# A change to a kernel

A Trainium2 kernel in raw Bass. Each change is traced through the code before it is run; then its result is given, and at the end why.

## The inputs

From the reference program:

~~~python
D_MODEL = 1024
BATCH = 1
SEQ = 1024
DEPTH = 1
DEC_BATCH = 8
DEC_SEQ = 4
PAST_LEN = 8192
PAGE_SIZE = 128
H_A = 4
HD_A = 128
D_A = H_A * HD_A
CONV_W = 4
GDN_CHUNK = 64
H_B = 4
DH_B = 64
D_B = H_B * DH_B
SGU_CHUNK = 128
H_C = 4
N_C = 64
D_C = H_C * N_C
RANK_W = 64
RANK_A = 64
RANK_G = 128
D_MIX = D_A + D_B + D_C
AB_SPLITS = (D_A, D_A, D_A, D_A, H_A, H_A, D_B, D_B)
C_SPLITS = (D_C, D_C, D_C, RANK_W, RANK_A, RANK_G)
C_OFF = sum(AB_SPLITS)
N_C_IN = sum(C_SPLITS)
N_IN = C_OFF + N_C_IN
N_GROUPS = 4
EXPERTS_PER_GROUP = 4
N_EXPERTS = N_GROUPS * EXPERTS_PER_GROUP
TOP_K_IN_GROUP = 2
D_FF_E = 512
NORM_EPS = 1e-6
LN_EPS = 1e-5
GN_EPS = 64e-5
kernel_name = "hymba_style_gdn_sgu_rwkv7_hmoe_step"
~~~

The reference program's inputs, by name, type and shape:

~~~text
x_prompt: float32 [1, 1024, 1024]
x_sample: float32 [8, 4, 1024]
state_gdn: float32 [1, 8, 4, 128, 128]
state_gdn_conv: float32 [1, 8, 3, 1536]
state_rwkv: float32 [1, 8, 4, 64, 64]
state_rwkv_shift: float32 [1, 8, 1024]
norm_mix: float32 [1, 1024]
norm_ffn: float32 [1, 1024]
norm_final: float32 [1024]
w_in: float32 [1, 1024, 3592]
gdn_conv_w: float32 [1, 4, 1536]
gdn_a_log: float32 [1, 4]
gdn_dt_bias: float32 [1, 4]
gdn_norm_w: float32 [1, 128]
sgu_ln_w: float32 [1, 256]
sgu_ln_b: float32 [1, 256]
sgu_w: float32 [1, 4, 128, 128]
sgu_b: float32 [1, 4, 128]
rwkv_mu: float32 [1, 1024]
rwkv_w0: float32 [1, 256]
rwkv_w_up: float32 [1, 64, 256]
rwkv_a0: float32 [1, 256]
rwkv_a_up: float32 [1, 64, 256]
rwkv_g_up: float32 [1, 128, 256]
rwkv_k_k: float32 [1, 256]
rwkv_k_a: float32 [1, 256]
rwkv_r_k: float32 [1, 4, 64]
rwkv_ln_w: float32 [1, 256]
rwkv_ln_b: float32 [1, 256]
w_out: float32 [1, 1024, 1024]
router_group_w: float32 [1, 1024, 4]
router_group_b: float32 [1, 4]
router_expert_w: float32 [1, 1024, 16]
router_expert_b: float32 [1, 16]
expert_w_gate: float32 [1, 16, 1024, 512]
expert_w_up: float32 [1, 16, 1024, 512]
expert_w_down: float32 [1, 16, 512, 1024]
~~~

## The kernel

This version passes the check below. Parts that the changes do not touch are left out, as marked.

~~~python
from contextlib import ExitStack
import math
import numpy as np
import concourse.bass as bass
from concourse import mybir
ds = bass.ds
F32 = mybir.dt.float32
U32 = mybir.dt.uint32
I32 = mybir.dt.int32
ALU = mybir.AluOpType
ACT = mybir.ActivationFunctionType
AX_X = mybir.AxisListType.X
P = 128
D = 1024
KD = D // P
SEQ = 1024
NT = SEQ // P
NB, TB = 8, 4
NS = NB * TB
NTOK = SEQ + NS
NEXT = NTOK + NB
TILES = NT + 1
CH = 352
H = 4
# ... lines 25 to 43 left out
NROWS = _at
# ... lines 45 to 53 left out
ROWS_SLOT, SLOTS, RING = 32, 96, 4
RESIDUAL_AT, ROUTE_SIZE = 2496, 448
SPARE = ROWS_SLOT * RING
ROUNDS = (SLOTS + 1) // RING + 1
TABLE = ROUNDS * RING + RING
ROUND = 1.5 * 2.0 ** 23
NE, NG, EPG, FF = 16, 4, 4, 512
# ... lines 61 to 67 left out
    def sb(self, name, *shape, dt=F32):
        return self.stack.enter_context(self.nc.sbuf_tensor(name, list(shape), dt))
def bc(ap, axis, n):
    u = ap.unsqueeze(axis)
    shape = list(u.shape)
    shape[axis] = n
    return u.to_broadcast(shape)
# ... lines 75 to 86 left out
BLOCKS = [slice(32 * b, 32 * b + 32) for b in range(4)]
def make_masks(pool, m, s):
# ... lines 89 to 94 left out
    def sel(view, pattern, base, chm, op=ALU.is_ge, fill=0.0):
# ... lines 96 to 129 left out
def build(nc, A, O, debug=None):
    with ExitStack() as root:
# ... lines 132 to 135 left out
        ps = root.enter_context(nc.psum_tensor("ps", [P, 8, 512], F32))
        C = Ctx(nc, root)
        m = Names()
        m.ident, m.ones, m.causal, m.blk64 = (C.sb(n, P, P) for n in ("ident", "ones", "causal", "blk64"))
        m.rw, m.lev = C.sb("rw_mask", P, 2, P), C.sb("lev_mask", P, 2, P)
        m.id32, m.after32 = C.sb("ident_blocks", P, 32), C.sb("minus_after_blocks", P, 32)
        m.causal4, m.rw4, m.blk4, m.seq4 = C.sb("causal4", NS, NS), C.sb("rw4_mask", NS, 2, NS), C.sb("blk4", NS, NS), C.sb("seq4", NS, NB)
        m.reset4 = C.sb("reset4", P, NS)
        vecs = C.sb("vecs", P, NROWS)
        m.omka = C.sb("one_minus_ka", P, 2)
# ... lines 146 to 153 left out
        Q = Ctx(nc, persist)
# ... lines 155 to 160 left out
        def vec(name, i=0, n=1):
            a = ROWS[name][0] + i
            return vecs[:, a:a + n]
        pre = [Q.sb(f"pre_{u}", P, 3 + SEQ + NB * (3 + TB)) for u in range(2)]
        kk = [pre[c][:, 0:NTOK] for c in range(2)]
        def place(name, off, *shape):
# ... lines 167 to 170 left out
        LATE = 14592
# ... lines 172 to 177 left out
        hT = place("hT", 4032, P, KD, NEXT)
        wbuf = [place(f"w_in_{u}", 12544 + 1024 * u, P, KD, P) for u in range(2)]
        wg = place("w_gate_cols", LATE, P, KD, 32)
        cst = place("conv_state_T", LATE + 256, P, 12, NB * 3)
# ... lines 182 to 207 left out
        at = {b: n for n, b in enumerate(order)}
# ... lines 209 to 245 left out
        early = sems("pre_", "zz z s w x0 out final".split())
        prompt_sems = Names(**{n: nc.alloc_semaphore(name="tp_" + n) for n in PROMPT_SEMS})
        prompt = prompt_stage(place, LATE, x_first, nc, A, O, prompt_sems, s, at["z3"] + 1, early, ps, m, g, gc_rows, near_inv)
        with nc.Block() as block:
            @block.sync
            def _(sp):
# ... lines 252 to 277 left out
                for dst, src in (
# ... lines 279 to 285 left out
                    sp.dma_start(dst, src).then_inc(s.small, 16)
# ... lines 287 to 370 left out
            def _(pe):
                def scaled_tile(i):
                    n, b = rows(i), 4 + 2 * (i % 2)
                    pe.wait_ge(s.dg, i + 1)
                    if i >= 2:
                        pe.wait_ge(s.hT, i - 1)
                    for k in range(KD):
                        last = pe.matmul(ps[:, b + k // 4, (k % 4) * P:(k % 4) * P + n], x[i][0:n, k * P:k * P + P], dg[i % 2][0:n, 0:n],
                                         start=True, stop=True)
                    last.then_inc(s.xT, 1)
# ... lines 381 to 436 left out
                scaled_tile(0)
                pe.wait_ge(s.rows, 16)
                pe.transpose(ps[:, 3, 0:KD], rowtab[0:KD], m.ident[0:KD, 0:KD]).then_inc(s.setupT, 1)
                for i in range(1, 4):
                    scaled_tile(i)
                begin("v0")
                pe.wait_ge(s.hT, 3)
                chunk("v0", 0)
                for i in range(4, 7):
# ... lines 446 to 453 stand in the diff
                for b in range(12):
                    pe.transpose(ps[:, 3, 24 * b:24 * b + 24], cs_in[:, b * P:b * P + P], m.ident[0:24, 0:24])
# ... lines 456 to 461 stand in the diff
                columns("v1")
# ... lines 463 to 480 left out
                def gate_columns():
                    pe.wait_ge(s.small, 16 * 11)
                    pe.wait_ge(s.vout, 3)
                    for k in range(KD):
                        for c in range(4):
                            pe.matmul(ps[NS * c:NS * c + NS, 6, 0:256], wg[:, k, :], hT[:, k, 256 * c:256 * c + 256], start=(k == 0), stop=(k == KD - 1))
# ... lines 487 to 494 left out
                def log_decay_sums():
# ... lines 496 to 500 left out
                    pe.matmul(ps[:, 6, 448:480], m.ones[0:NS, :], gsel[:].rearrange("p b h -> p (b h)"), start=True, stop=True).then_inc(s.gate_pe, 1)
# ... lines 502 to 521 left out
                def part(n, *cs):
                    def parts():
                        if n == 0 and cs[0] == 0:
                            pe.wait_ge(s.gate_act, GATE_ACT["rows"])
                        if n == 3 and cs[0] == 0:
                            pe.wait_ge(s.near_read, 1)
                        for c in cs:
                            norm_chunk(n, c)
                    return parts
                def near_grams_a():
                    pe.wait_ge(s.nrm_done, 4)
                    pe.wait_ge(s.nrm_ln, 3 * 3)
                    for t in range(NT):
                        for h in range(H):
                            n = ((t % 4) * H + h) * 32
                            for b, r in enumerate(BLOCKS):
# ... lines 538 to 540 left out
                def near_grams_c(e):
                    def go():
# ... lines 543 to 545 left out
                        for h in range(H):
                            q, n = slice(64 * (h % 2), 64 * (h % 2) + 64), (2 * e + h // 2) * 32
                            for r in BLOCKS:
# ... lines 549 to 555 stand in the diff
                         ("c4", 2): [near_grams_c(4), near_grams_c(5)], ("c5", 0): [near_grams_c(6), near_grams_c(7)]}
                block("c2")
                block("c3")
# ... lines 559 to 590 left out
            def _(act):
# ... lines 592 to 601 left out
                def out(b, dst, f, bias=0.0):
                    act.wait_ge(s.pj, at[b] + 1)
                    act.activation(dst.rearrange("p (a n) -> p a n", n=CH), pbank(b)[:, :, 0:CH], f, bias=bias).then_inc(s.ev, 1)
                def out_conv(j):
                    b, u = f"q{j}", j % 2
                    act.wait_ge(s.pj, at[b] + 1)
                    if j == 0:
                        act.wait_ge(s.vec, 1)
# ... lines 610 to 638 left out
                def norm_logs(n, *cs):
                    dst = acc[n] if n < 2 else rs
                    if n == 3:
                        act.wait_ge(s.nrm_done, 9)
                    for c in cs:
                        act.wait_ge(s.nrm, 3 * n + c + 1)
                        act.activation(dst[:, c * CH:c * CH + CH], ps[:, 6 + (n + c) % 2, 0:CH], ACT.Ln, bias=L2_EPS).then_inc(s.nrm_ln, 1)
                def norm_exp(n):
                    dst = acc[n] if n < 2 else rs
                    act.drain()
                    act.activation(dst, dst, ACT.Exp, scale=-0.5).then_inc(s.rs, 1)
# ... lines 650 to 696 left out
                act.drain()
                act.wait_ge(s.decay, 1)
# ... lines 699 to 707 stand in the diff
                act.wait_ge(s.pj, at["tails"] + 1)
                act.activation(tails_rows.rearrange("p (a n) -> p a n", n=512), pbank("tails")[0:27], ACT.Copy).then_inc(s.ev, 1)
                norm_logs(2, 0, 1, 2)
# ... lines 711 to 713 left out
                norm_logs(3, 0, 1, 2)
# ... lines 715 to 721 left out
                for j in range(2):
                    out(f"l{j}", lw[:, j, :], ACT.Sigmoid, vec("rwkv_w0", j))
                for j in range(2):
                    out(f"l{2 + j}", bb[:, j, :], ACT.Sigmoid, vec("rwkv_a0", j))
# ... lines 726 to 750 left out
            def _(dve):
                for u in range(2):
                    dve.memset(pre[u][:, 0:3], 0.0)
                dve.memset(st4[:], 1.0)
                dve.drain()
                dve.sem_inc(s.vec, 1)
# ... lines 757 to 762 left out
                def channels(i):
                    n, b = rows(i), 4 + 2 * (i % 2)
                    dve.wait_ge(s.xT, i + 1)
                    dve.tensor_tensor(hT[:, :, tokens(i):tokens(i) + n], ps[:, b:b + 2, :].rearrange("p a (k n) -> p (a k) n", n=P)[:, :, 0:n],
                                      bc(vec("norm_mix", 0, KD), 2, n), ALU.mult).then_inc(s.hT, 1)
                dve.wait_ge(s.ident, 1)
                diagonal(0)
                dve.wait_ge(s.setupT, 1)
                dve.tensor_copy(vecs[:, 0:KD], ps[:, 3, 0:KD]).then_inc(s.vec, 1)
                dve.drain()
                for i in range(TILES):
# ... lines 774 to 787 stand in the diff
                def last_tokens(half):
                    dve.wait_ge(s.shT, half + 1)
# ... lines 790 to 796 left out
                def centre(i):
                    t0, k, n = batches[i]
                    src = ps[0:n, 6:8, :].rearrange("p a (h d) -> p (a h) d", d=HC)[:, 0:k * H, :]
                    mu, var, c3, s3 = stat(i, 0), stat(i, 1), of_batch(i, vc), of_batch(i, sqv)
# ... lines 801 to 805 left out
                    dve.tensor_tensor(c3, src, bc(mu, 2, HC), ALU.subtract).then_inc(s.vc, 1)
                    dve.drain()
                    dve.tensor_tensor(s3, c3, c3, ALU.mult)
                    dve.drain()
                    dve.tensor_reduce(var, s3, AX_X, ALU.add).then_inc(s.var, 1)
                def scale(i):
                    t0, k, n = batches[i]
                    c3 = of_batch(i, vc)
                    c2 = vc[0:n, t0:t0 + k].rearrange("p t h d -> p t (h d)")
# ... lines 815 to 819 left out
                    dve.tensor_tensor(c2, c2, bc(lnwb[0:n, 1, :], 1, k), ALU.add).then_inc(s.vn, 1)
                def gate(i):
# ... lines 822 to 824 left out
                    for c in range(2):
                        o = tmp.rearrange("p t h d -> p (t h d)")[:, c * 512:c * 512 + k * n]
                        src = ps[:, 6:8, :].rearrange("p a (j c n) -> p (a j) c n", j=2, c=2)[:, 0:k, c, 0:n]
                        dst = ub[:, c, tokens(t0):tokens(t0) + k * n]
# ... lines 829 to 869 left out
                def removal_key(c):
                    dve.drain()
                    dve.tensor_scalar(kk[c], cb[:, 2 + c, :], vec("rwkv_k_k", c), None, ALU.mult).then_inc(s.kr, 1)
# ... lines 873 to 908 left out
                def near_a():
# ... lines 910 to 917 left out
                    dve.tensor_tensor(LcA[:], LcA[:], bc(m.id32[:], 1, NT * H), ALU.add).then_inc(s.near_rows, 1)
                def near_c():
# ... lines 920 to 924 left out
                    dve.tensor_tensor(LcC[:], LcC[:], bc(m.id32[:], 1, NT * H), ALU.add).then_inc(s.near_rows, 1)
# ... lines 926 to 989 left out
                for c in range(2):
                    dve.scalar_tensor_tensor(kc_part, bb[:, c, :], vec("rwkv_k_a", c), cb[:, 2 + c, :], ALU.mult, ALU.mult)
                    dve.drain()
                    dve.scalar_tensor_tensor(cb[:, 2 + c, :], cb[:, 2 + c, :], m.omka[:, c:c + 1], kc_part, ALU.mult, ALU.add).then_inc(s.kc, 1)
# ... lines 994 to 1026 left out
        nc.clear_and_free_semaphores(list(prompt_sems.values()) + list(s.values()))
        nc.all_engine_barrier()
# ... lines 1029 to 1035 stand in the diff
        moe_sems = sems("e_", MOE_SEMS)
        output_stage(nc, A, O, sems("o_", TAIL_SEMS), early, moe_sems, ps, m, g, x_first, route, h2_rows, sum_rows, gc_sample)
        experts(nc, A, O, moe_sems, sems("f_", FIN_SEMS), ps, m, g, route, h2_rows, sum_rows)
# ... lines 1039 to 1043 left out
def prompt_stage(place, late, x_first, nc, A, O, s, pr, z3, early, ps, m, g, gc_rows, near_inv):
    at_end = [0]
    def sb(name, *shape):
        at_end[0] += math.prod(shape[1:]) + 7 & ~7
        return place("p_" + name, at_end[0] - (math.prod(shape[1:]) + 7 & ~7), *shape)
# ... lines 1049 to 1055 left out
    S, XA, vnew = sb("S", P, H, P), sb("XA", P, H, P), sb("vnew", P, H, P)
# ... lines 1057 to 1069 left out
    gq, at, KR = [gq0, gq1], [at0, at1], [KR0, KR1]
# ... lines 1071 to 1077 left out
    two = lambda a: a.rearrange("p (c n) -> p c n", c=2)
# ... lines 1079 to 1083 left out
    def pool_tiles(pool):
# ... lines 1085 to 1126 left out
        for t in range(-1, NT):
# ... lines 1128 to 1148 left out
            if t >= 0:
                pool.tensor_tensor(rk[:], g.cb[:, 0:2, cols(t)], g.cb[:, 2:4, cols(t)], ALU.mult)
                pool.drain()
                pool.tensor_tensor(rk[:], rk[:], bc(g.vec("rwkv_r_k", 0, 2), 2, P), ALU.mult).then_inc(s.bon, 1)
# ... lines 1153 to 1172 left out
    def pe_tiles(pe, columns_z3):
# ... lines 1174 to 1179 left out
        for t in range(-1, NT):
# ... lines 1181 to 1291 left out
            def norm_sum():
                pe.wait_ge(s.sqo, now)
                pe.wait_ge(s.Sup, now)
                pe.matmul(ps[:, 4, :], m.ones[:], flat(sq[:]), start=True, stop=True).then_inc(s.osum, 1)
# ... lines 1296 to 1505 left out
    def dve_tiles(dve):
# ... lines 1507 to 1520 left out
        for t in range(-1, NT):
# ... lines 1522 to 1566 left out
            def gated():
                dve.wait_ge(s.sqo, now)
                dve.scalar_tensor_tensor(g.zg[:, :, cols(t)], bank(6), g.vec("gdn_norm_w"), g.zg[:, :, cols(t)], ALU.mult, ALU.mult).then_inc(s.og, 1)
# ... lines 1570 to 1617 left out
    def sp_tiles(sp):
# ... lines 1619 to 1641 left out
        sp.dma_start(x_first[:], A["x_prompt"][0, 0:P]).then_inc(early.x0, 16)
# ... lines 1643 to 1662 left out
    S = [g.qkv[:, 8 + h, 0:SEQ].rearrange("p (b v) -> p b v", b=NB) for h in range(H)]
# ... lines 1664 to 1671 left out
def output_stage(nc, A, O, s, pre, moe_sems, ps, m, g, x_first, route, h2_rows, sum_rows, gc_sample):
    wo = g.qkv[:, 0:KD, 0:D]
    S, zin, Z = sample_views(g)
# ... lines 1675 to 1685 left out
    with ExitStack() as st:
        T = Ctx(nc, st)
        kbm, pairs_of = T.sb("s_k_windows", P, H, 36 * NB), T.sb("pairs_of_choices", P, 2 * TILES, ROWS_SLOT)
        wr = T.sb("w_router", P, KD, 32)
        T.sb("up_to_residual", P, RESIDUAL_AT - ROUTE_SIZE - H * 36 * NB - 2 * TILES * ROWS_SLOT - KD * 32)
        xy = T.sb("residual", P, NT, D)
        T.sb("under_residual_first", P, D)
        ssq = T.sb("ffn_ssq", P, TILES, 2)
        part = T.sb("logit_parts", P, P)
# ... lines 1695 to 1699 left out
        place = T.sb("r_place", P, 2, TILES, NG + NE)
        before_t = T.sb("r_chosen_before", P, TILES - 1, NE)
        valid = route.valid
        strict = T.sb("strictly_before", P, P)
        iota = T.sb("iota_row", P, P)
        sel = T.sb("choice_onehot", P, 2, TILES, NE)
        sel2 = T.sb("choice_product", P, 2, TILES, NE)
        sels = T.sb("chosen", P, TILES, NE)
        rank = T.sb("rank", P, TILES, NE)
# ... lines 1709 to 1716 left out
        Aid = g.ub[:].rearrange("p a n -> p (a n)")[:, 2 * TILES * ROWS_SLOT:6 * TILES * ROWS_SLOT].rearrange("p (a n) -> p a n", n=2 * ROWS_SLOT)
        den = T.sb("r_choice_den", P, TILES)
        Arow, Bcol = row_choice_views(g)
# ... lines 1720 to 1724 left out
        kdec, Xs, vnew, on, sj = (wide(a) for a in range(5))
# ... lines 1726 to 1729 left out
        LB, at, atq, gct = (g.cb[:, 2, 896 + a * NS:928 + a * NS] for a in range(4))
# ... lines 1731 to 1737 left out
        q = [slice(NS * h, NS * h + NS) for h in range(H)]
        r = [slice(64 * (h % 2), 64 * (h % 2) + 64) for h in range(H)]
# ... lines 1740 to 1744 left out
            return ps[:, (4 if i == LAST else 2) + a, :].rearrange("p (k n) -> p k n", n=P)
        logit_bank = lambda i: 7 if i == LAST else 2
# ... lines 1747 to 1754 stand in the diff
            def _(sp):
                sp.dma_start(gch, gc_sample.partition_broadcast(P)).then_inc(s.gql, 16)
                for h in range(H):
                    sp.dma_start(gct[q[h], :], gc_sample[h, :].partition_broadcast(NS)).then_inc(s.gql, 16)
                sp.dma_start(xy[:, 1, :], A["x_prompt"][0, P:2 * P]).then_inc(s.x0, 16)
                sp.dma_start(wr[:, :, 0:NG], A["router_group_w"][0].rearrange("(k p) c -> p k c", p=P)).then_inc(s.wr, 16)
                sp.dma_start(wr[:, :, NG:NG + NE], A["router_expert_w"][0].rearrange("(k p) c -> p k c", p=P)).then_inc(s.wr, 16)
                sp.dma_start(rb[:, 0:NG], A["router_group_b"][0].partition_broadcast(P)).then_inc(s.wr, 16)
                sp.dma_start(rb[:, NG:NG + NE], A["router_expert_b"][0].partition_broadcast(P)).then_inc(s.wr, 16)
                sp.wait_ge(pre.final, 16 * 3)
# ... lines 1765 to 1770 left out
                for i in range(6):
                    out_rows(i)
                    if i == 0:
                        sp.wait_ge(s.zeros, 1)
                        for spare_of in (h2_rows, sum_rows):
                            sp.dma_start(spare_of[NTOK:NTOK + SPARE, :].rearrange("(r p) d -> p r d", p=ROWS_SLOT),
# ... lines 1777 to 1794 left out
                sp.wait_ge(s.xo, 16 * (TILES + 2))
            @block.gpsimd
# ... lines 1797 to 1803 stand in the diff
                pool.tensor_tensor(ax[:], ac[:], g.lw[:, :, sm], ALU.subtract).then_inc(s.aex, 1)
                pool.memset(kbm[:], 0.0)
# ... lines 1806 to 1818 left out
                pool.tensor_tensor(windows(kbm[:]), by_seq(g.qkv[:, 4:8, sm]), by_seq(egn), ALU.mult)
# ... lines 1820 to 1830 left out
                pool.wait_ge(s.zadd, 1)
                for h in range(H):
# ... lines 1833 to 1838 stand in the diff
                    pool.tensor_tensor(Aid[:, of_c, 0:ROWS_SLOT], Arow[:, of_c], behind[:], ALU.mult).then_inc(s.id, 1)
            @block.tensor
            def _(pe):
                def project(i, half, ks=range(KD)):
                    n = rows(i)
                    if i >= 1 and ks[0] == 0:
                        pe.wait_ge(s.x2, 2 * (i - 1) + half + 1)
                    for k in ks:
                        last = pe.matmul(ps[0:n, half, :], mix[k][:, where(i)], wo[:, k, half * 512:half * 512 + 512], start=(k == 0), stop=(k == KD - 1))
                    if ks[-1] == KD - 1:
                        last.then_inc(s.out, 1)
                def transposes(i, halves=(0, 1)):
# ... lines 1851 to 1853 left out
                    elif i >= 1:
                        pe.wait_ge(s.hT, i)
# ... lines 1856 to 1861 left out
                def router(i, halves=(0, 1)):
# ... lines 1863 to 1865 left out
                    for a in halves:
                        if i == LAST and a == 1:
                            pe.wait_ge(s.hTd, 1)
                        else:
                            pe.wait_ge(s.hT, i + 1)
                        for k in range(4 * a, 4 * a + 4):
                            last = pe.matmul(ps[BLOCKS[k % 4], logit_bank(i), 32:32 + n], wr[:, k, :], h2T[u][:, k, 0:n], start=a == 0, stop=a == 1)
                    if halves[-1] == 1:
                        last.then_inc(s.lp, 1)
                def logits(i):
                    n = rows(i)
                    pe.wait_ge(s.lpc, i + 1)
                    pe.matmul(ps[0:n, logit_bank(i), 0:W], part[:, 0:n], m.id32[:, 0:W], start=True, stop=True).then_inc(s.lg, 1)
                def project_around(i, middle):
                    project(i, 1, range(4))
                    middle()
                    project(i, 1, range(4, KD))
                def both(dst, w, cols, start=False, stop=False):
                    for c in range(2):
                        last = pe.matmul(dst, w, sel[:, c, cols].rearrange("p t e -> p (t e)"), start=start and c == 0, stop=stop and c == 1)
                    return last
                def ranks_first():
# ... lines 1888 to 1905 stand in the diff
                        for j in range(2):
# ... lines 1907 to 1909 left out
                def masks_by_head():
                    pe.wait_ge(s.i4, 1)
                    pe.wait_ge(s.zc, 1)
                    e = i4[0:NS].rearrange("p h n -> p (h n)")
# ... lines 1914 to 1955 left out
                def residuals():
                    pe.wait_ge(s.kqd, 1)
                    pe.wait_ge(pre.s, 16 * H)
# ... lines 1959 to 2023 left out
                def state_out():
                    pe.wait_ge(s.zdec, 1)
                    for b in range(NB):
                        for j in range(2):
                            a = 2 * b + j
# ... lines 2029 to 2037 stand in the diff
                transposes(0)
                level_y()
                project(2, 0)
# ... lines 2041 to 2045 left out
                project(3, 0)
# ... lines 2047 to 2051 left out
                project(4, 0)
# ... lines 2053 to 2056 left out
                project(5, 0)
# ... lines 2058 to 2067 left out
                project(7, 0)
# ... lines 2069 to 2073 left out
                project(8, 0, range(4))
                logits(6)
                project(8, 0, range(4, KD))
                transposes(7)
                project(8, 1, range(4))
                transposes(8, (0,))
                router(7)
                project(8, 1, range(4, KD))
# ... lines 2082 to 2088 left out
                for c in range(2):
                    pe.wait_ge(s.id, c + 1)
# ... lines 2091 to 2101 stand in the diff
                    n, u = rows(i), i % 2
                    act.wait_ge(s.x2, 2 * i + 2)
# ... lines 2104 to 2115 left out
                def parts_out(i):
# ... lines 2117 to 2119 left out
                    act.activation(part[:, 0:n], ps[:, logit_bank(i), 32:32 + n], ACT.Copy).then_inc(s.lpc, 1)
                def to_channels(i):
# ... lines 2122 to 2127 left out
                    last.then_inc(s.hT, 1)
# ... lines 2129 to 2200 left out
                for a, (t0, t1) in enumerate(parts):
                    act.wait_ge(s.exd, a + 1)
                    act.activation(route.exps[:, t0:t1], route.exps[:, t0:t1], ACT.Exp).then_inc(s.ex, 1)
            @block.vector
            def _(dve):
                def residual(i, half):
                    n = rows(i)
                    if i:
                        dve.wait_ge(s.out, 2 * i + half - 1)
                    else:
                        dve.wait_ge(pre.out, half + 1)
                    x = x_tile(i)[:, half * 512:half * 512 + 512]
                    dve.tensor_tensor(x, x, ps[0:n, half, :], ALU.add).then_inc(s.x2, 1)
# ... lines 2214 to 2216 left out
                    dve.wait_ge(s.rs, i + 1)
                    dve.scalar_tensor_tensor(L[0:n, t, :], ps[0:n, logit_bank(i), 0:W], ssq[0:n, i, 0:1], rb[0:n], ALU.mult, ALU.add).then_inc(s.lgd, 1)
# ... lines 2219 to 2224 stand in the diff
                dve.memset(pairs_of[:], 0.0)
                dve.memset(before_t[:, 0], 0.0)
# ... lines 2227 to 2235 left out
                dve.tensor_tensor(strict[:], m.causal[:], m.ident[:], ALU.subtract)
                dve.tensor_tensor_scan(iota[:], m.ones[:], m.ones[:], 0.0, ALU.mult, ALU.add)
# ... lines 2238 to 2240 left out
                dve.tensor_reduce(back[:], strict[:], AX_X, ALU.add)
                dve.drain()
                dve.tensor_scalar(back[:], back[:], -4.0, None, ALU.mult)
                dve.tensor_scalar(spare[:], iota[:, 0:ROWS_SLOT], 4.0, 4.0 * NTOK, ALU.mult, ALU.add)
                dve.tensor_scalar(quad[:], quad[:], 1.0 - 4.0 * ROWS_SLOT, 4.0 * (NTOK + P - 1), ALU.mult, ALU.add)
                dve.drain()
                dve.tensor_scalar(ids[:], ids[:], back[:], None, ALU.add)
                dve.tensor_tensor(quad[:], quad[:], back[:], ALU.add)
                dve.drain()
# ... lines 2250 to 2257 stand in the diff
                dve.wait_ge(s.gql, 16 * (H + 1))
                dve.tensor_scalar(at, gct, GC, 0.0, ALU.subtract, ALU.min).then_inc(s.dtp, 1)
# ... lines 2260 to 2265 left out
                residual(0, 1)
# ... lines 2267 to 2274 left out
                dve.wait_ge(s.x0, 16)
                residual(1, 0)
                dve.wait_ge(s.wr, 16 * 4)
                dve.tensor_tensor(wr[:], wr[:], bc(g.vec("norm_ffn", 0, KD), 2, 32), ALU.mult).then_inc(s.wrn, 1)
                residual(1, 1)
# ... lines 2280 to 2339 left out
                def choose(t0, t1):
                    V = L[:, t0:t1].rearrange("p t (s k) -> p (t s) k", k=EPG)
                    n = (t1 - t0) * (1 + NG)
                    pair = pairs_of[:].rearrange("p a n -> p (a n)")[:, 0:16 * n].rearrange("p (s k) -> p s k", k=16)
                    for d in range(1, EPG):
                        last = 5 * (EPG - 1 - d) + 1
                        dve.tensor_tensor(pair[:, :, d:d + last:5], V[:, :, d:EPG], V[:, :, 0:EPG - d], ALU.is_gt)
                        dve.tensor_tensor(pair[:, :, 4 * d:4 * d + last:5], V[:, :, 0:EPG - d], V[:, :, d:EPG], ALU.is_ge)
                    dve.drain()
                    places = better[:, t0 * (1 + NG):t1 * (1 + NG)]
                    step(dve.tensor_reduce, places, pair.rearrange("p s (i j) -> p s i j", j=EPG), AX_X, ALU.add)
                    of = lambda a, b: better[:, a * (1 + NG):b * (1 + NG)].rearrange("p (t s) k -> p t (s k)", s=1 + NG)
                    dve.tensor_scalar(place[:, 0, t0:min(t1, NT)], of(t0, min(t1, NT)), 0.0, None, ALU.is_equal)
                    if t1 > NT:
                        dve.tensor_scalar(place[:, 0, NT:TILES], of(NT, TILES), 0.0, valid[:], ALU.is_equal, ALU.mult)
                    step(dve.tensor_scalar, place[:, 1, t0:t1], of(t0, t1), 1.0, None, ALU.is_equal)
                    for c in range(2):
                        last = dve.tensor_tensor(by_place(sel[:, c, t0:t1]), bc(place[:, 0, t0:t1, 0:NG], 2, EPG),
                                                 place[:, c, t0:t1, NG:W].rearrange("p t (g e) -> p t e g", e=EPG), ALU.mult)
                    return last
                def exponents(t0, t1):
                    dve.tensor_reduce(gmx[:, t0:t1], L[:, t0:t1, 0:NG], AX_X, ALU.max)
                    for c in range(2):
                        dve.tensor_tensor(by_place(sel2[:, c, t0:t1]), by_place(sel[:, c, t0:t1]), el[:, t0:t1], ALU.mult)
                    dve.drain()
                    dve.tensor_tensor(route.exps[:, t0:t1, 0:NG], L[:, t0:t1, 0:NG], bc(gmx[:, t0:t1], 2, NG), ALU.subtract)
                    step(dve.tensor_reduce, top[:, :, t0:t1], sel2[:, :, t0:t1], AX_X, ALU.add)
                    dve.tensor_tensor(route.exps[:, t0:t1, NG], top[:, 1, t0:t1], top[:, 0, t0:t1], ALU.subtract).then_inc(s.exd, 1)
                residual(7, 1)
                logits(6)
                residual(8, 0)
                dve.drain()
                choose(*parts[0])
                dve.drain()
                step(dve.tensor_tensor, sels[:, 0:NT - 1], sel[:, 0, 0:NT - 1], sel[:, 1, 0:NT - 1], ALU.add)
                for t in range(NT - 1):
                    last = step(dve.tensor_tensor, before_t[:, t + 1], before_t[:, t], sels[:, t], ALU.add)
                last.then_inc(s.chosen, 1)
                logits(7)
                residual(8, 1)
                dve.wait_ge(s.h2p, TILES + 1)
                dve.tensor_copy(h2T[LAST % 2][:, 4:8, 0:rows(LAST)], xT_of(LAST, 1)[:, :, 0:rows(LAST)]).then_inc(s.hTd, 1)
# ... lines 2382 to 2389 stand in the diff
                step(dve.tensor_scalar, ntile[:], totals, 1.0 / ROWS_SLOT, -(ROWS_SLOT + 1.0) / (2 * ROWS_SLOT), ALU.mult, ALU.add)
                step(dve.tensor_scalar, ntile[:], ntile[:], ROUND, None, ALU.add)
                step(dve.tensor_scalar, ntile[:], ntile[:], 1.0 - ROUND, 2.0, ALU.add, ALU.max)
                step(dve.tensor_tensor_scan, incl[:], m.ones[:, 0:NE], ntile[:], 0.0, ALU.mult, ALU.add)
                step(dve.tensor_tensor, first[:], incl[:], ntile[:], ALU.subtract)
                dve.wait_ge(s.ex, 2)
                step(dve.tensor_reduce, den[:], route.exps[:, :, 0:NG], AX_X, ALU.add)
                step(dve.scalar_tensor_tensor, den[:], route.exps[:, :, NG], 1.0, den[:], ALU.add, ALU.mult)
                step(dve.reciprocal, route.w[:, 0], den[:])
                step(dve.tensor_tensor, route.w[:, 1], route.exps[:, :, NG], route.w[:, 0], ALU.mult)
                step(dve.tensor_scalar, route.w[:, :, NT], route.w[:, :, NT], route.valid[:], None, ALU.mult)
                dve.wait_ge(s.rank, 1)
                step(dve.scalar_tensor_tensor, rank[:], bc(first[:], 1, TILES), float(ROWS_SLOT), ranks, ALU.mult, ALU.add)
                step(dve.tensor_tensor, sel2[:], sel[:], bc(rank[:], 1, 2), ALU.mult)
                step(dve.tensor_reduce, rk[:], sel2[:], AX_X, ALU.add)
                step(dve.tensor_scalar, fl[:], rk[:], 1.0 / ROWS_SLOT, -(ROWS_SLOT - 1.0) / (2 * ROWS_SLOT), ALU.mult, ALU.add)
                step(dve.tensor_scalar, fl[:], fl[:], ROUND, None, ALU.add)
                step(dve.tensor_scalar, sk[:], fl[:], -ROUND, None, ALU.add)
                step(dve.scalar_tensor_tensor, fl[:], sk[:], -float(ROWS_SLOT), rk[:], ALU.mult, ALU.add)
                pairs = lambda a: a.rearrange("p c t -> p (c t)")
                dve.tensor_tensor(Arow, bc(iota[:, 0:ROWS_SLOT], 1, 2 * TILES), bc(pairs(fl[:]), 2, ROWS_SLOT), ALU.is_equal).then_inc(s.row, 1)
                dve.wait_ge(s.row, 1)
                for c in range(2):
                    of_c = slice(c * TILES, c * TILES + TILES)
                    dve.tensor_tensor(Aid[:, of_c, ROWS_SLOT:2 * ROWS_SLOT], Arow[:, of_c], bc(route.w[:, c], 2, ROWS_SLOT), ALU.mult).then_inc(s.rw, 1)
                    dve.tensor_tensor(Bcol[:, of_c], bc(iota[:, 0:TABLE], 1, TILES), bc(sk[:, c], 2, TABLE), ALU.is_equal).then_inc(s.slot, 1)
                dve.memset(route.first[:, 0:1], 0)
                dve.tensor_copy(route.first[:, 1:NE + 1], first[:])
                dve.tensor_copy(route.first[:, NE + 1:NE + 2], incl[:, NE - 1:NE])
                dve.tensor_scalar(by_ring[:], ring_at[:], incl[:, NE - 1:NE], 1.0 / RING, ALU.add, ALU.mult)
                step(dve.tensor_scalar, fours[:], incl[:, NE - 1:NE], 1.0 / RING, (2.0 - RING + 1.0) / (2 * RING), ALU.mult, ALU.add)
                dve.tensor_scalar(by_ring[:], by_ring[:], ROUND, None, ALU.add)
                step(dve.tensor_scalar, fours[:], fours[:], ROUND, None, ALU.add)
                dve.tensor_scalar(route.first[:, NE + 4:NE + 4 + RING], by_ring[:], -ROUND, 16.0, ALU.add, ALU.mult)
# ... lines 2424 to 2430 stand in the diff
                dve.wait_ge(s.table, 3)
                dve.tensor_copy(route.weight[:], table_w)
# ... lines 2433 to 2455 left out
def experts(nc, A, O, s, f, ps, m, g, route, h2_rows, sum_rows):
    with ExitStack() as st:
        T = Ctx(nc, st)
# ... lines 2459 to 2482 left out
        with nc.Block() as block:
# ... lines 2484 to 2492 left out
            def _(sp):
# ... lines 2494 to 2511 left out
                sp.wait_ge(s.gu, bound(sp, NE - 2))
# ... lines 2513 to 2517 left out
                for t in range(TILES):
                    sp.wait_ge(f.y, t + 1)
                    dst = O["y_prompt"][0, t * P:t * P + P, :] if t < NT else O["y_sample"].rearrange("b t d -> (b t) d")
                    sp.dma_start(dst, x[t][0:n[t]]).then_inc(f.out, 16)
                sp.wait_ge(f.out, 16 * TILES)
            @block.gpsimd
            def _(pool):
                def gather(r):
                    pool.indirect_dma_start(ring[r][:], None, quarter_rows,
                                            bass.IndirectOffsetOnAxis(ap=idx[:, r:r + 1], axis=0)).then_inc(in_ring[r], 16)
                def next_rows(q, r, loads, copies):
                    pool.wait_ge(in_ring[r], 16 * loads)
                    pool.wait_ge(s.xTp, q + 1)
                    if copies is not None:
                        pool.wait_ge(s.xg, q)
                        pool.wait_ge(s.ix, copies)
                    pool.tensor_copy(idx[:, r:r + 1], route.token[:, ds(q + RING, 1)]).then_inc(s.ix, 1)
                    if copies is not None or r:
                        gather((r + RING - 1) % RING)
                    pool.tensor_copy(xg[:], ring[r][:]).then_inc(s.xg, 1)
                def add_rows(q, r, stored, copies):
# ... lines 2539 to 2541 left out
                    pool.wait_ge(s.ix, copies)
# ... lines 2543 to 2553 stand in the diff
                    next_rows(r + RING, r, 2, RING + 2 * r + 1)
                with pool.Fori(1, m) as i:
                    for r in range(RING):
                        q = RING * i + r
                        add_rows(q, r, i + 1 if r == RING - 1 else i, RING + 2 * q)
                        next_rows(q + RING, r, i + 2, RING + 2 * q + 1)
# ... lines 2560 to 2568 left out
            def _(pe):
# ... lines 2570 to 2581 left out
                def down_before(q, u, loads):
                    pe.wait_ge(in_d[u], 16 * loads)
                    pe.wait_ge(s.hT, q)
# ... lines 2585 to 2608 left out
            def _(act):
# ... lines 2610 to 2616 left out
                def rows_out(q, r, stored=None):
# ... lines 2618 to 2620 left out
                    act.activation(y[r][:], y_bank[:, 0:QD], ACT.Copy, scale=route.weight[:, ds(q, 1)]).then_inc(s.acc, 1)
# ... lines 2622 to 2632 left out
                act.wait_ge(f.ones, 1)
# ... lines 2634 to 2642 left out
            def _(dve):
# ... lines 2644 to 2649 left out
                def channels(q):
                    dve.wait_ge(s.xTp, q + 2)
                    dve.tensor_tensor(xT[:], xr[:], bc(nf, 2, ROWS_SLOT), ALU.mult).then_inc(s.xT, 1)
                def hidden(q, first=False):
# ... lines 2654 to 2658 left out
                    dve.transpose(heT[:], he[:]).then_inc(s.hT, 1)
                dve.memset(ssq[:], 1.0).then_inc(f.ones, 1)
# ... lines 2661 to 2719 left out
~~~

## The check

Each version is built for the chip and then run in the instruction-level simulator with its race detector on. The run must end, and the outputs must be finite and agree with the reference within bounds. A version can fail by a data race, a semaphore race, a deadlock, NaN or inf, wrong values, a read of memory that it has not written, or a refusal by the build. The simulator fills memory that was never written with NaN and refuses most reads of bytes that still belong to an earlier tile. The race detector takes semaphore waits and drains, with what follows from them, as order. Queue order serves between TensorE's matmuls and transposes, except in the row-tile case below; on another engine it does not order a compute instruction's write after an earlier compute instruction's read, whatever the distance. It also counts as data races, when nothing orders them, two engines on one PSUM bank and 32-partition quadrant, reads included; two matmuls from different row tiles of one tiling mode into one bank and quadrant; and two Pool instructions in which different Q7 cores both read or both write the same 16 partitions, the cores being counted from each operand's start partition. A wait on an engine's compute instruction covers its earlier compute instructions. Most reads of SBUF or PSUM bytes last written under another tensor's name are refused, padding included.

## Change 1, to the kernel above

~~~diff
--- before.py
+++ after.py
@@ -446,8 +446,6 @@
                     scaled_tile(i)
                 pe.wait_ge(s.hT, 6)
                 chunk("v0", 1)
-                for i in range(7, TILES):
-                    scaled_tile(i)
                 pe.wait_ge(s.vec, 2)
                 pe.wait_ge(s.cs, 16 * (len(ROWS) + 1))
                 pe.transpose(ps[:, 3, 352:352 + NROWS], rowtab, m.ident[0:NROWS, 0:NROWS])
@@ -456,6 +454,8 @@
                 for k in range(KD):
                     last = pe.transpose(ps[:, 3, 288 + NB * k:288 + NB * k + NB], hp_in[:, k * P:k * P + P], m.ident[0:NB, 0:NB])
                 last.then_inc(s.setupT, 1)
+                for i in range(7, TILES):
+                    scaled_tile(i)
                 pe.wait_ge(s.hT, TILES)
                 pe.wait_ge(s.hT, TILES + 1)
                 chunk("v0", 2).then_inc(s.pj, 1)
@@ -549,7 +549,7 @@
                                 last = pe.matmul(ps[r, 6 + h % 2, n:n + 32], eac[e % 4][q, h // 2, r], eax[e % 4][q, h // 2, r], start=True, stop=True)
                         last.then_inc(s.near_gram, 1)
                     return go
-                steps = {("c2", 0): [part(0, 0, 1)], ("c2", 1): [part(0, 2)], ("c2", 2): [part(1, 0, 1)], ("c3", 0): [part(1, 2)],
+                steps = {("c2", 0): [part(0, 0, 1)], ("c3", 0): [part(0, 2)], ("c3", 1): [part(1, 0, 1)], ("c3", 2): [part(1, 2)],
                          ("c6", 0): [part(2, 0, 1)], ("c6", 1): [part(2, 2)], ("c6", 2): [near_grams_a],
                          ("c7", 1): [part(3, 0, 1)], ("c7", 2): [part(3, 2)],
                          ("c4", 0): [near_grams_c(0), near_grams_c(1)], ("c4", 1): [near_grams_c(2), near_grams_c(3)],
@@ -699,9 +699,8 @@
                 act.activation(decA[:], decA[:], ACT.Exp).then_inc(s.near_exp, 1)
                 norm_logs(0, 0, 1, 2)
                 norm_exp(0)
-                norm_logs(1, 0, 1)
                 out_shift(2)
-                norm_logs(1, 2)
+                norm_logs(1, 0, 1, 2)
                 norm_exp(1)
                 square(0)
                 out_shift(3)
@@ -774,14 +773,15 @@
                     if i + 1 < TILES:
                         diagonal(i + 1)
                     channels(i)
+                    if i == 6:
+                        dve.wait_ge(s.setupT, 2)
+                        dve.tensor_copy(vecs[:, KD:NROWS], ps[:, 3, 352 + KD:352 + NROWS])
+                        dve.drain()
+                        dve.tensor_scalar(m.omka[:], vec("rwkv_k_a", 0, 2), -1.0, 1.0, ALU.mult, ALU.add)
+                        dve.tensor_copy(hT[:, :, NTOK:NEXT], ps[:, 3, 288:288 + KD * NB].rearrange("p (k b) -> p k b", b=NB))
+                        dve.tensor_copy(cst[:].rearrange("p a b -> p (a b)"), ps[:, 3, 0:12 * 24]).then_inc(s.hT, 1)
                 for u in range(2):
                     dve.memset(shift[u][:, 0:1], 0.0)
-                dve.wait_ge(s.setupT, 2)
-                dve.tensor_copy(vecs[:, KD:NROWS], ps[:, 3, 352 + KD:352 + NROWS])
-                dve.drain()
-                dve.tensor_scalar(m.omka[:], vec("rwkv_k_a", 0, 2), -1.0, 1.0, ALU.mult, ALU.add)
-                dve.tensor_copy(hT[:, :, NTOK:NEXT], ps[:, 3, 288:288 + KD * NB].rearrange("p (k b) -> p k b", b=NB))
-                dve.tensor_copy(cst[:].rearrange("p a b -> p (a b)"), ps[:, 3, 0:12 * 24]).then_inc(s.hT, 1)
                 dve.wait_ge(s.masks, 1)
                 dve.wait_ge(s.sgT, 1)
                 dve.tensor_tensor(sguT[:], ps[:, 6, :].rearrange("p (h t) -> p h t", h=H), bc(m.causal[:], 1, H), ALU.mult).then_inc(s.sgTd, 1)
@@ -1029,7 +1029,7 @@
         F = Ctx(nc, root)
         route = Names(w=F.sb("choice_weights", P, 2, TILES), token=F.sb("slot_rows", P, TABLE, dt=U32),
                       idx=F.sb("gather_rows", P, RING, dt=U32), exps=F.sb("choice_exps", P, TILES, NG + 1), valid=F.sb("valid_sample_row", P, 1),
-                      i4=F.sb("ident_by_head", 2 * NS, H, NS),
+                      i4=F.sb("ident_by_head", P, H, NS),
                       weight=F.sb("slot_weights", P, TABLE), first=F.sb("first_slot", P, NE + 4 + RING, dt=U32))
         h2_rows = nc.dram_tensor("h2_rows", [NTOK + SPARE, D], F32, kind="Internal").ap()
         sum_rows = nc.dram_tensor("sum_rows", [NTOK + SPARE, D], F32, kind="Internal").ap()
@@ -1747,8 +1747,8 @@
         parts = ((0, NT - 1), (NT - 1, TILES))
         counts, totals, table, table4 = ps[:, 6, 0:TILES * NE], ps[:, 3, 0:NE], ps[:, 4, 0:TABLE], ps[:, 5, 0:TABLE]
         table_w = ps[:, 7, 128:128 + TABLE]
-        once = place[0:2 * ROWS_SLOT].rearrange("p c t n -> p (c t n)")[:, 0:TABLE]
-        i4 = route.i4
+        once = place.rearrange("p c t n -> p (c t n)")[:, 0:TABLE]
+        i4, i4w = route.i4, kbm[:, 0, 0:P].rearrange("p (h n) -> p h n", h=H)
         by_group = lambda a: a.rearrange("p h n -> p (h n)")
         with nc.Block() as block:
             @block.sync
@@ -1797,7 +1797,12 @@
             def _(pool):
                 pool.tensor_copy(i4[0:NS], bc(m.ident[0:NS, 0:NS], 1, H))
                 pool.tensor_copy(l4[:], bc(m.lev[0:NS, 1, 0:NS], 1, H)).then_inc(s.i4, 1)
-                pool.tensor_copy(i4[NS:2 * NS], bc(m.ident[NS:2 * NS, NS:2 * NS], 1, H))
+                pool.drain()
+                pool.memset(i4[BLOCKS[1]], 0.0)
+                pool.drain()
+                pool.tensor_copy(i4[BLOCKS[2]], bc(m.id32[BLOCKS[2]], 1, H))
+                pool.drain()
+                pool.memset(i4[BLOCKS[3]], 0.0)
                 pool.drain()
                 pool.memset(krm[:], 0.0)
                 pool.wait_ge(s.scan, 1)
@@ -1833,6 +1838,12 @@
                     zz = Z[r[h], :, :, h // 2, r[h]]
                     last = pool.tensor_tensor(zz, zz, bc(el[r[h], h // 2, :].rearrange("p (q b) -> p q b", q=2), 3, HC), ALU.mult)
                 last.then_inc(s.zdec, 1)
+                pool.drain()
+                pool.memset(i4w, 0.0)
+                pool.drain()
+                for b in BLOCKS[1::2]:
+                    pool.tensor_copy(i4w[b], bc(m.id32[b], 1, H))
+                pool.drain()
                 pool.wait_ge(s.row, 1)
                 for c in range(2):
                     of_c = slice(c * TILES, c * TILES + TILES)
@@ -1888,18 +1899,17 @@
                     pe.wait_ge(s.chosen, 1)
                     n = (NT - 1) * NE
                     both(counts[:, 0:n], strict[:], slice(0, NT - 1), start=True)
-                    pe.matmul(counts[:, 0:n], m.ones[:], before_t[:, 0:NT - 1].rearrange("p t e -> p (t e)"), start=False, stop=True)
+                    pe.matmul(counts[:, 0:n], m.ones[:], before_t[:, 0:NT - 1].rearrange("p t e -> p (t e)"), start=False, stop=False)
+                    for t in range(NT - 1, TILES):
+                        pe.matmul(counts[:, t * NE:t * NE + NE], m.ones[:], before_t[:, NT - 1], start=False, stop=False)
                 def ranks_last():
                     pe.wait_ge(s.chosen, 2)
                     a, b, c = ((NT - 1 + x) * NE for x in range(3))
                     pe.matmul(totals, m.ones[:], before_t[:, NT - 1], start=True, stop=False)
-                    both(totals, m.ones[:], slice(NT - 1, NT))
-                    both(totals, m.ones[:], slice(NT, TILES), stop=True).then_inc(s.tot, 1)
-                    both(counts[:, a:b], strict[:], slice(NT - 1, NT), start=True)
-                    pe.matmul(counts[:, a:b], m.ones[:], before_t[:, NT - 1], start=False, stop=True)
-                    both(counts[:, b:c], strict[:], slice(NT, TILES), start=True)
-                    pe.matmul(counts[:, b:c], m.ones[:], before_t[:, NT - 1], start=False, stop=False)
-                    both(counts[:, b:c], m.ones[:], slice(NT - 1, NT), stop=True).then_inc(s.rank, 1)
+                    pe.matmul(totals, m.ones[:], sels[:, NT - 1], start=False, stop=False)
+                    pe.matmul(totals, m.ones[:], sels[:, NT], start=False, stop=True).then_inc(s.tot, 1)
+                    pe.matmul(counts[:, b:c], m.ones[:], sels[:, NT - 1], start=False, stop=False)
+                    pe.matmul(counts[:, a:c], strict[:], sels[:, NT - 1:TILES].rearrange("p t e -> p (t e)"), start=False, stop=True).then_inc(s.rank, 1)
                 def state_in():
                     pe.wait_ge(pre.z, 16 * 2 * H)
                     for b in range(NB):
@@ -2029,9 +2039,9 @@
                             last = pe.transpose(ps[:, 4 + a // 4, (a % 4) * P:(a % 4) * P + P], Z[:, b // 4, b % 4, j, :], m.ident[:])
                     last.then_inc(s.zo, 1)
                 state_in()
+                project(1, 0)
                 masks_by_head()
                 grams_a()
-                project(1, 0)
                 grams_c()
                 flip()
                 project(1, 1)
@@ -2091,11 +2101,11 @@
                     pe.wait_ge(s.rw, c + 1)
                     pe.wait_ge(s.slot, c + 1)
                     for a in range(c * TILES, c * TILES + TILES):
-                        last = pe.matmul(table[0:2 * ROWS_SLOT], Aid[:, a, :], Bcol[:, a, :], start=(a == 0), stop=(a == 2 * TILES - 1))
+                        last = pe.matmul(table[64 * (a % 2):64 * (a % 2) + 64], Aid[:, a, :], Bcol[:, a, :], start=a < 2, stop=a >= 2 * TILES - 2)
                 last.then_inc(s.table, 1)
                 pe.wait_ge(s.once, 1)
-                pe.matmul(table4, by_group(i4[0:NS]), once[0:NS], start=True, stop=True).then_inc(s.table, 1)
-                pe.matmul(table_w, by_group(i4[NS:2 * NS]), once[NS:2 * NS], start=True, stop=True).then_inc(s.table, 1)
+                pe.matmul(table4, by_group(i4[:]), once, start=True, stop=True).then_inc(s.table, 1)
+                pe.matmul(table_w, by_group(i4w), once, start=True, stop=True).then_inc(s.table, 1)
             @block.scalar
             def _(act):
                 def norm(i):
@@ -2219,6 +2229,8 @@
                 for j in range(2):
                     last = dve.tensor_tensor_scan(ac[:, j, :], m.reset4[:], g.lw[:, j, sm], 0.0, ALU.mult, ALU.add)
                 last.then_inc(s.scan, 1)
+                dve.wait_ge(pre.x0, 16)
+                residual(0, 0)
                 for j in range(2):
                     last = dve.scalar_tensor_tensor(srk[:, j, :], g.cb[:, j, sm], g.vec("rwkv_r_k", j), g.cb[:, 2 + j, sm], ALU.mult, ALU.mult)
                 last.then_inc(s.bon, 1)
@@ -2250,8 +2262,6 @@
                 dve.tensor_tensor(behind[:], bc(ids[:], 2, ROWS_SLOT), bc(spare[:], 1, TILES), ALU.subtract)
                 dve.drain()
                 dve.tensor_scalar(behind[:, NT, :], behind[:, NT, :], valid[:], None, ALU.mult)
-                dve.wait_ge(pre.x0, 16)
-                residual(0, 0)
                 dve.wait_ge(s.mk, 1)
                 dve.tensor_copy(mk[:], ps[:, 4, 0:171]).then_inc(s.mkc, 1)
                 dve.drain()
@@ -2382,8 +2392,9 @@
                 exponents(*parts[0])
                 logits(8)
                 dve.drain()
-                choose(*parts[1]).then_inc(s.chosen, 1)
+                choose(*parts[1])
                 dve.drain()
+                dve.tensor_tensor(sels[:, NT - 1:TILES], sel[:, 0, NT - 1:TILES], sel[:, 1, NT - 1:TILES], ALU.add).then_inc(s.chosen, 1)
                 exponents(*parts[1])
                 ranks = counts.rearrange("p (t e) -> p t e", e=NE)
                 dve.wait_ge(s.tot, 1)
@@ -2424,7 +2435,7 @@
                 dve.tensor_scalar(route.first[:, NE + 2:NE + 3], fours[:], 1.0 - ROUND, None, ALU.add)
                 dve.tensor_scalar(route.first[:, NE + 3:NE + 4], fours[:], -ROUND, None, ALU.add)
                 dve.wait_ge(s.table, 1)
-                dve.tensor_copy(once, table[0:2 * ROWS_SLOT]).then_inc(s.once, 1)
+                dve.tensor_copy(once, table).then_inc(s.once, 1)
                 dve.wait_ge(s.table, 2)
                 dve.tensor_scalar(route.idx[:], table4[:, 0:RING], quad[:], None, ALU.add)
                 dve.tensor_scalar(route.token[:], table4, quad[:], None, ALU.add)
@@ -2543,11 +2554,14 @@
                     pool.tensor_copy(sidx[:, (r + 1) % RING:(r + 1) % RING + 1], sum_of[:, ds(q + 1, 1)]).then_inc(s.ix, 1)
                     pool.indirect_dma_start(quarter_sums, bass.IndirectOffsetOnAxis(ap=sidx[:, r:r + 1], axis=0), y[r][:], None,
                                             compute_op=ALU.add).then_inc(out_y[r], 16)
-                for r in range(RING):
+                for r in range(2):
+                    gather(r)
+                next_rows(0, 0, 1, None)
+                for r in range(2, RING):
                     gather(r)
                 m = more_rounds(pool)
-                for r in range(RING):
-                    next_rows(r, r, 1, r if r else None)
+                for r in range(1, RING):
+                    next_rows(r, r, 1, r)
                 pool.wait_ge(s.st, 1)
                 for r in range(RING):
                     add_rows(r, r, 1 if r == RING - 1 else None, RING + 2 * r)
~~~

### Trace

1. The diff, in order.
   - PE setup: `scaled_tile(7)` and `scaled_tile(8)` move after the `setupT` transposes (banks 3 to 7; `s.hT`, `s.setupT`).
   - `steps`: norm parts (0,2), (1,0,1), (1,2) move into c3 (banks 6 and 7).
   - ACT: `norm_logs(1, 0, 1)` moves behind `out_shift(2)`.
   - DVE: the `vecs`/`omka`/`hT`/`cst` copies move into the tile loop at i == 6.
   - `i4` becomes 128 partitions; `once` becomes 128 partitions of `place`; `i4w` is a view of `kbm`.
   - Pool fills `i4` blocks 1 to 3, then `i4w` after `zdec`.
   - Ranks are regrouped (banks 6 and 3); `project(1, 0)` moves ahead of the masks.
   - `table` is accumulated in two column halves (bank 4); `table4` and `table_w` use K = 128 (banks 5 and 7).
   - DVE: `residual(0, 0)` moves earlier; `sels[7:9]` is added; `once` copies the whole `table`.
   - `experts`: `next_rows(0, 0, 1, None)` now sits between gathers 1 and 2.

2. Setup: does the new DVE wait form a cycle? At i = 6 DVE has issued `diagonal(7)` and `channels(6)` (`hT` = 7), then waits `setupT` 2. PE needs `hT` 6, `vec` 2 and `cs` for that, all available without tile 7. Next `scaled_tile(7)` waits `dg` 8 (diagonal(7), issued) and `hT` 6. DVE's extra increment makes `hT` 8. `scaled_tile(8)` waits `dg` 9, which DVE gives at i = 7 ahead of `channels(7)`, and `hT` 7. No cycle.

3. Does the shifted count weaken a wait? Tile 8 writes banks 4 and 5, last read by `channels(6)`, whose increment is the 7th, before the extra one. The final counts are 9 for `channels(7)` and 10 for `channels(8)`. PE waits for both `TILES` and `TILES + 1` = 10 before `chunk("v0", 2)`, so that chunk sees everything. Bank 3 is read by DVE while PE writes banks 6/7 and 4/5 only. Placement of the x tiles against `cst` is left out.

4. Norm parts. `block("c2")` and `block("c3")` are adjacent. ACT waits `nrm` 3 for part (0,2), which PE now issues inside c3, while ACT has not yet evacuated c2. Does c3 need c2's evacuation? The lines of `begin` and `pbank` are left out; blocks are three chunks wide and two such sets fit banks 0 to 5, so c3 would need the block before c2, which ACT's order puts before `out_shift(2)`. With that, PE reaches ("c3", 0). Part (1,2) is nrm index 5, on bank 7; it can need at most ACT's logs of chunks 3 and 4. ACT reaches those after `out_shift(2)`, which needs c2, already complete. The visible order has no cycle.

5. `i4` values. The stationary matrix is `i4[:]` as [128, 128]. Block 0 is an identity repeated over H, block 1 zero, block 2 `m.id32`, block 3 zero. `table4[32h+n]` = once[n] + once[64+n], the ids of both halves. `i4w` has blocks 1 and 3, giving the weight rows 32+n and 96+n. Every partition is written: `memset(i4w)` covers all 128, and blocks 0 to 3 of `i4` are each written once. The full memset and the copies at partitions 32 and 96 are served by different Q7 cores, and a `pool.drain()` stands between. The `i4` free size is unchanged, so there is no space question.

6. PE reading `i4` and `i4w`: Pool drains, then runs the `Aid` products with `.then_inc(s.id, 1)`, and PE waits `s.id`. Those bytes are thus ordered. `masks_by_head` reads only `i4[0:NS]`, untouched by later writes.

7. Does the `kbm` write overtake readers? `kbm` holds the key windows, read by PE at the sample state step. Pool writes `i4w` after `s.zadd` and its own `zdec`, before waiting `s.row`. The producer of `zadd` and the `kbm` reads are left out. `residuals` waits for the windows (`s.kqd`), while `zadd` ends a state update, which normally comes later on PE. The printed lines show no violation, but this is the least covered access.

8. `once`. `place` is [P, 2, 9, 20] = 360 words; `TABLE` = 25·4 + 4 = 104. The view is `place.rearrange(...)` on the tensor itself, a form that tensors support as APs do. DVE's own reads of `place` precede it by many draining steps. The copy waits `s.table` 1.

9. Table halves. a = 0 starts partitions 0–63, a = 1 starts 64–127. The Trainium skill's PSUM page says a start clears the bank only on the quadrants written, so neither start clears the other half. Stops fall at a = 16 and 17. Contraction is over 128 rows in both, so there is one row tile and only the column tile differs. Upper partitions of bank 4 held tile 8's transposes, whose readers' `hT` and `hTd` are waited for in `router(8)`.

10. Ranks. `ranks_first` starts bank 6 over columns 0:112, clearing the bits of the whole bank. Columns 112:128 and 128:144 are then written with `start=False`, thus overwritten with ones·before_t[7]. `before_t` has indices 0 to 7, in range. In `ranks_last`, tile 8 gains ones·sels[7], and both tiles gain strict·sels. Tile 7 = earlier + strict·sels7; tile 8 = earlier + all of tile 7 + strict·sels8, equal to the old sums. `totals` = before_t[7] + sels7 + sels8. Any start in bank 6 between the two would spoil this: transposes use 2 to 5, logits 2 or 7, totals 3, none bank 6.

11. `sels[:, 7:9]` is computed after `choose(*parts[1])` and a drain, and carries the second `s.chosen`. PE reads it only after `chosen` 2. `valid` is already in `place[:, 0, NT]`, which multiplies both choices.

12. `residual(0, 0)` moves ahead of `srk` with its `pre.x0` wait and its own `pre.out` 1. It gives `x2` = 1. `project(1, 0)` waits `x2` 1, so bank 0 has been read before it is overwritten. DVE needs only earlier blocks before that point in the printed lines, and `mk` is awaited later on DVE. PE blocking at `project(1, 0)` is released without masks. `s.out` order stays (1,0), (1,1).

13. `experts`. `next_rows(0, 0, 1, None)` waits `in_ring[0]` 16, so gather 0 has finished with `idx[:, 0]` before the copy replaces it. Gathers 2 and 3 read columns 2 and 3, untouched. `xTp` 1 precedes any `xg` use and cannot need rings 2 or 3. r = 1 then waits `xg` 1 and `ix` 1 and issues `gather(0)`; counts match the old loop (`copies` = r). `add_rows` still sees `RING` copies.

14. Weighing. No printed line yields a fault. The riskiest new access is the Pool write of `i4w` into `kbm`: its readers on the far side are closed by `s.id`, the old readers only by `zadd`, whose source is unseen. Second is the evacuation dependence of c3. The forecast is a pass, with a data race on `kbm` as the main alternative.

Verdict before the run: it passes the check (chance of passing: 71 in 100).

### Result

The version passed the check.

## Why change 1 passed

A near version failed with a data race:

~~~text
PsumBankConflict: PSUM bank conflict (core 0): PE WRITE(ps) and the earlier PE WRITE(ps) both use PSUM bank 5, partitions 0-31, and nothing orders them: the earlier instruction is PE instruction #2887 and engine PE is only synchronized with PE instructions through #2886. PSUM collision: two Tensor Engine matmuls from different row tiles (stationary operands at SBUF partitions 0 and 64, tiling mode 32x128) write the same PSUM bank quadrant (partitions 0-127 and 0-127) without ordering. The PE array runs different row tiles of one tiling mode concurrently; on trn2 this is NRT error 1004 (PSUM_COLLISION) at 4 or more fp32 columns per matmul and silently wrong sums at 1-2 columns.
[cut]
~~~

From that version to this one:

~~~diff
--- before.py
+++ after.py
@@ -1749,5 +1749,5 @@
         table_w = ps[:, 7, 128:128 + TABLE]
         once = place.rearrange("p c t n -> p (c t n)")[:, 0:TABLE]
-        i4 = route.i4
+        i4, i4w = route.i4, kbm[:, 0, 0:P].rearrange("p (h n) -> p h n", h=H)
         by_group = lambda a: a.rearrange("p h n -> p (h n)")
         with nc.Block() as block:
@@ -1798,6 +1798,10 @@
                 pool.tensor_copy(i4[0:NS], bc(m.ident[0:NS, 0:NS], 1, H))
                 pool.tensor_copy(l4[:], bc(m.lev[0:NS, 1, 0:NS], 1, H)).then_inc(s.i4, 1)
-                for b in BLOCKS[1:]:
-                    pool.tensor_copy(i4[b], bc(m.id32[b], 1, H))
+                pool.drain()
+                pool.memset(i4[BLOCKS[1]], 0.0)
+                pool.drain()
+                pool.tensor_copy(i4[BLOCKS[2]], bc(m.id32[BLOCKS[2]], 1, H))
+                pool.drain()
+                pool.memset(i4[BLOCKS[3]], 0.0)
                 pool.drain()
                 pool.memset(krm[:], 0.0)
@@ -1835,4 +1839,10 @@
                     last = pool.tensor_tensor(zz, zz, bc(el[r[h], h // 2, :].rearrange("p (q b) -> p q b", q=2), 3, HC), ALU.mult)
                 last.then_inc(s.zdec, 1)
+                pool.drain()
+                pool.memset(i4w, 0.0)
+                pool.drain()
+                for b in BLOCKS[1::2]:
+                    pool.tensor_copy(i4w[b], bc(m.id32[b], 1, H))
+                pool.drain()
                 pool.wait_ge(s.row, 1)
                 for c in range(2):
@@ -2095,7 +2105,6 @@
                 last.then_inc(s.table, 1)
                 pe.wait_ge(s.once, 1)
-                for dst, of in ((table4, BLOCKS[0::2]), (table_w, BLOCKS[1::2])):
-                    pe.matmul(dst, by_group(i4[of[0]]), once[of[0]], start=True, stop=False)
-                    pe.matmul(dst, by_group(i4[of[1]]), once[of[1]], start=False, stop=True).then_inc(s.table, 1)
+                pe.matmul(table4, by_group(i4[:]), once, start=True, stop=True).then_inc(s.table, 1)
+                pe.matmul(table_w, by_group(i4w), once, start=True, stop=True).then_inc(s.table, 1)
             @block.scalar
             def _(act):
~~~

The easiest place to break was the fold of `once` into `table4` and `table_w`. Each output sums two 32-row blocks, 64 partitions apart. The lines that keep it right are `pe.matmul(table4, by_group(i4[:]), once, start=True, stop=True)` and its `i4w` twin: one matmul over all 128 rows, hence one row tile. Unwanted rows are cancelled by data: `i4` is zero in `BLOCKS[1]` and `BLOCKS[3]`, `i4w` in `BLOCKS[0]` and `BLOCKS[2]`.

The near version instead issued `i4[of[0]]` with `start=True` and then `i4[of[1]]` with `start=False`, for `BLOCKS[0::2]`. Those operands start at partitions 0 and 64, and both matmuls write all of `table4`. The message reports exactly that: bank 5, stationary operands at 0 and 64, mode 32x128. The `table_w` pair, at 32 and 96 in bank 7, had the same form; no run shows its failure.

The deciding rule, that two row tiles of one mode may not write one bank and quadrant unordered, is in the message, and the Trainium skill's PSUM page agrees, with error 1004 or silently wrong sums.

The `table` matmuls keep K = 128 and differ only in column half.

On a chip. No chip run of this version is shown, and a pass in the simulator leaves that open.

The trace in hindsight. The forecast was right, but the decisive risk was closed only in part: step 5 checked the values of `i4` and `i4w`, and step 9 applied the row-tile test to `table` alone, never to `table4` and `table_w`.

Step 10 is incomplete in "transposes use 2 to 5 ... none bank 6", which holds for `transposes` but leaves out those of `state_out`: it writes `ps[:, 4 + a // 4, ...]` with a up to 15, so banks 4 to 7, bank 6 for a = 8 to 11. Its call is not printed, so the printed lines do not show that it falls outside the span from `ranks_first` to `ranks_last`; the pass clears the counts in the simulator.

Step 1 is false in "(1,2) move into c3": it already stood at `("c3", 0)` and moved to `("c3", 2)`.

Steps 4 and 7 rested on left-out lines; the pass settles the c3 cycle and the `kbm` race for the checker.

To carry over. When a change sums several partition blocks into one PSUM bank and quadrant, check each matmul's start partition and row count: accumulating from different row tiles of one tiling mode conflicts unless something orders the matmuls, while one 128-row matmul with zeroed stationary blocks does not, provided every row of both operands is written.
